# A change to a kernel

A Trainium2 kernel in Tile. Each change is traced through the code before it is run; then its result is given, and at the end why.

## The inputs

From the reference program:

~~~python
D_MODEL = 1024
BATCH = 1
SEQ = 1024
DEPTH = 1
EPS = 1e-6
POOL_WINDOWS = (2, 4, 8, 16)
N_POOL_GROUPS = len(POOL_WINDOWS)
POOL_WIDTH = D_MODEL // 2
POOL_GC = POOL_WIDTH // N_POOL_GROUPS
HEAD_DIM = 64
N_Q_HEADS = (D_MODEL // 2) // HEAD_DIM
N_KV_HEADS = 2
GROUP = N_Q_HEADS // N_KV_HEADS
ATTN_WIDTH = N_Q_HEADS * HEAD_DIM
KV_WIDTH = N_KV_HEADS * HEAD_DIM
WINDOW = 128
BLOCK = 128
NEG_INF = -1e30
ROPE_THETA = 500000.0
ROT_DIM = HEAD_DIM // 4
N_BRANCHES = 2
GATE_WIDTH = N_BRANCHES * D_MODEL
IN_SPLITS = (POOL_WIDTH, POOL_WIDTH + ATTN_WIDTH, POOL_WIDTH + ATTN_WIDTH + KV_WIDTH,
             POOL_WIDTH + ATTN_WIDTH + 2 * KV_WIDTH)
IN_WIDTH = POOL_WIDTH + ATTN_WIDTH + 2 * KV_WIDTH + GATE_WIDTH
D_FF = 4 * D_MODEL
kernel_name = "hybrid_pool_swa_sink_gated_block"
_drawn_inputs = setup_inputs
def setup_inputs(seed: int = 0) -> dict:
    key = jax.random.key(seed)
    ks = jax.random.split(key, 16)
    nrm = jax.random.normal
    f32 = jnp.float32
    def gain(k):
        return 1.0 + 0.1 * nrm(k, (DEPTH, D_MODEL), f32)
    return {
        "x": nrm(ks[0], (BATCH, SEQ, D_MODEL), f32),
        "g_mix_pre": gain(ks[1]),
        "w_in": nrm(ks[2], (DEPTH, D_MODEL, IN_WIDTH), f32) * D_MODEL ** -0.5,
        "b_in": 0.02 * nrm(ks[3], (DEPTH, IN_WIDTH), f32),
        "w_pool": nrm(ks[4], (DEPTH, N_POOL_GROUPS, POOL_GC, POOL_GC), f32) * POOL_GC ** -0.5,
        "pool_scale": 1.0 + 0.1 * nrm(ks[5], (DEPTH, POOL_WIDTH), f32),
        "attn_sinks": 0.5 * nrm(ks[6], (DEPTH, N_Q_HEADS), f32),
        "w_branch_pool": nrm(ks[7], (DEPTH, POOL_WIDTH, D_MODEL), f32) * POOL_WIDTH ** -0.5,
        "w_branch_attn": nrm(ks[8], (DEPTH, ATTN_WIDTH, D_MODEL), f32) * ATTN_WIDTH ** -0.5,
        "w_out": nrm(ks[9], (DEPTH, D_MODEL, D_MODEL), f32) * D_MODEL ** -0.5,
        "g_mix_post": gain(ks[10]),
        "g_mlp_pre": gain(ks[11]),
        "w_up": nrm(ks[12], (DEPTH, D_MODEL, D_FF), f32) * D_MODEL ** -0.5,
        "w_down": nrm(ks[13], (DEPTH, D_FF, D_MODEL), f32) * D_FF ** -0.5,
        "g_mlp_post": gain(ks[14]),
    }
def setup_inputs(seed=0):
    import zlib
    import numpy as np
    out = dict(_drawn_inputs(seed))
    spreads = {}
    factors = {'b_in': 3.3, 'attn_sinks': 8.0}
    for name, (base, spread) in spreads.items():
        noise = np.random.default_rng([zlib.crc32(name.encode()), seed]).standard_normal(out[name].shape)
        drawn = base * np.exp(spread * noise) if base else spread * noise
        out[name] = __import__('jax').numpy.asarray(drawn.astype(out[name].dtype))
    for name, factor in factors.items():
        out[name] = (out[name] * factor).astype(out[name].dtype)
    return out
~~~

## The kernel

This version passes the check below. Parts that the changes do not touch are left out, as marked.

~~~python
import numpy as np
from contextlib import ExitStack
import concourse.bass as bass
import concourse.tile as tile
from concourse import mybir
from concourse._compat import with_exitstack
F32 = mybir.dt.float32
F32R = mybir.dt.float32r
AF = mybir.ActivationFunctionType
ALU = mybir.AluOpType
AX = mybir.AxisListType
P = 128
S = 1024
D = 1024
NT = S // P
NK = D // P
EPS = 1e-6
NEG = -1e30
WINDOWS = (2, 4, 8, 16)
NH = 8
HD = 64
ROT = 16
THETA = 500000.0
F = 4096
NF = F // P
HEAD_ORDER = (0, 4, 1, 5, 2, 6, 3, 7)
PASSES = ((0, 0), (0, 1), (1, 0))
C_ID = 0
C_MASK = C_ID + P
C_COS = C_MASK + 2 * P
C_SIN = C_COS + NT * 8
C_CNT = C_SIN + NT * 8
C_N = C_CNT + 16
V_G = 0
V_BU = V_G + 8
V_BG = V_BU + 4
V_PS = V_BG + 16
V_GM = V_PS + 4
V_N = V_GM + 8
@with_exitstack
def block_kernel(ctx: ExitStack, tc, xt, x, consts, vecs, sinks, b_qkv, g_post, g_mlp_post,
                 w_qkv, w_u, w_g, w_pool, w_bp, w_ba, w_o, w_up, w_dn, x1_dram, spill, y_dram, wbp_dram, f_dram, r_dram, out):
    nc = tc.nc
    act, dve, pool, pe = nc.scalar, nc.vector, nc.gpsimd, nc.tensor
    cp = ctx.enter_context(tc.tile_pool(name="cp", bufs=1))
    bcp = ctx.enter_context(tc.tile_pool(name="bcp", bufs=2))
    st = ctx.enter_context(tc.tile_pool(name="st", bufs=3))
    wp = ctx.enter_context(tc.tile_pool(name="wp", bufs=6))
    sp = ctx.enter_context(tc.tile_pool(name="sp", bufs=3))
    psa_pool = tc.tile_pool(name="psa", bufs=1, space=bass.MemoryType.PSUM)
    psum = {"pool": psa_pool.__enter__(), "bufs": {"sc": 1, "at": 3, "mm": 3}}
    z_dram, u_dram = (spill[i:j] for i, j in ((0, 16), (16, 20)))
    cnt = [0]
    def nm(s):
        cnt[0] += 1
        return f"{s}_{cnt[0]}"
    def stage(shape):
        return st.tile([P] + shape, F32, tag="st", name=nm("st"))
    def wslot(shape):
        return wp.tile([P] + shape, F32R, tag="wh", name=nm("wh"))
    yp_pool = tc.tile_pool(name="yy", bufs=4, side="right")
    yy = yp_pool.__enter__()
    ga_ = ctx.enter_context(tc.tile_pool(name="ga", bufs=6))
    ap_pool = tc.tile_pool(name="ap", bufs=1)
    ap_ = ap_pool.__enter__()
    def at(tag, bufs, shape, dt=F32):
        return ap_.tile([P] + shape, dt, tag=tag, name=nm(tag), bufs=bufs)
    def bank(tag, shape=None):
        return psum["pool"].tile([P] + (shape or [512]), F32, tag=tag, name=nm(tag), bufs=psum["bufs"][tag])
    def small(n=8, tag="sm"):
        return sp.tile([P, n], F32, tag=tag, name=nm(tag))
    def flat(t):
        return t.rearrange("p a b -> p (a b)")
    def f32(ap):
        return ap.bitcast(F32)
    def split(hi, lo, src, eng=dve, first=None):
        if first is None:
            act.copy(hi, src)
        else:
            first.tensor_copy(hi, src)
        eng.tensor_tensor(lo, src, f32(hi), ALU.subtract)
# ... lines 82 to 96 left out
    ROOT_D = D ** -0.5
# ... lines 98 to 114 left out
    cst = cp.tile([P, C_N], F32, name="cst")
    vec = cp.tile([P, V_N], F32, name="vec")
    ssq = cp.tile([P, NT], F32, name="ssq")
    ms1 = cp.tile([P, NT], F32, name="ms1")
    eps_y = cp.tile([P, NT], F32, name="eps_y")
    cp.tile([P, 40], F32, name="room")
    snk = cp.tile([P, NH], F32, name="snk")
    nsnk = cp.tile([P, NH], F32, name="nsnk")
    r1 = cp.tile([P, NT], F32, name="r1")
    eps = cp.tile([P, 1], F32, name="eps")
    dve.memset(eps, EPS)
    pad = sp.tile([P, 32], F32, name="pad", bufs=1)
    dve.memset(pad, NEG)
    ws_first = stage([768])
    nc.scalar.dma_start(ws_first[:, :512], w_qkv[0][:, :512])
    warm = small(1, "warm")
    act.activation(warm, eps, AF.Identity)
    ident = cst[:, C_ID:C_ID + P]
    from_prev = cst[:, C_MASK:C_MASK + P].bitcast(mybir.dt.uint32)
    own_t = cst[:, C_MASK + P:C_MASK + 2 * P]
    neg = pad[:, :1]
    def bcast(src, n):
        t = bcp.tile([P, 1024], F32, tag="bc", name=nm("bc"))
        nc.sync.dma_start(t[:, :n], src.unsqueeze(0).broadcast_to([P, n]))
        return t
    xpool = tc.tile_pool(name="xp", bufs=16, side="right", reuse_waits="tile")
    xp = xpool.__enter__()
    xs_ = []
    wq, wkv = [], []
    zeros = xp.tile([P, 2, 512], F32R, tag="x", name="zeros")
    dve.memset(f32(zeros[:, 0, :]), 0.0)
    def mm_q(n, k, bq):
        for j, (xh, h) in enumerate(PASSES):
            pe.matmul(bq, xs_[k][n // 4][:, xh, n % 4 * P:(n % 4 + 1) * P], wq[k][:, h, :],
                      start=k == 0 and j == 0, stop=k == NK - 1 and j == 2)
    def bkv_of(n):
        return bkv[n // 2 * 2][:, n % 2, :] if n < 4 else bkv[n][:, 0, :]
    def mm_kv(n, k, joint=False):
        for j, (xh, h) in enumerate(PASSES):
            pe.matmul(bkv_of(n), xs_[k][n // 4][:, xh, n % 4 * P:(n % 4 + 1) * P],
                      wkv[k // 2][:, h, k % 2, :], start=k == 0 and j == 0 and not (joint and n % 2),
                      stop=k == NK - 1 and j == 2 and not (joint and n % 2 == 0))
    bq01 = bank("sc", [2, 512])
    bq = {0: bq01[:, 0, :], 1: bq01[:, 1, :], 2: bank("mm"), 3: bank("mm")}
# ... lines 159 to 162 left out
    def token_square(n):
        t = at("s8", 3, [D])
        nc.sync.dma_start(t, x[n])
        act.activation(t, t, AF.Square, accum_out=ssq[:, n:n + 1])
    def cast_x(t, xs, gk, c, o):
        d = slice(c.start - o, c.stop - o)
        act.activation(t[:, 0, d], xs[:, c], AF.Identity, scale=gk)
        dve.scalar_tensor_tensor(t[:, 1, d], xs[:, c], gk, f32(t[:, 0, d]), ALU.mult, ALU.subtract)
    QUARTER, FIRST, SECOND = slice(0, 128), slice(0, 512), slice(512, 1024)
    REST = slice(128, 512)
    owed_x = []
    for k in range(NK):
        xs = at("s4", 4, [S])
        ws = stage([768]) if k else ws_first
        if k == 0:
            nc.sync.dma_start(vec, vecs)
# ... lines 179 to 187 left out
        if k < 2:
            owed_x.append((k, xs))
        elif k == 2:
            for k_, x_ in owed_x:
                nc.sync.dma_start(x_[:, SECOND], xt[k_][:, SECOND])
        halves_ = [xp.tile([P, 2, 512], F32R, tag="x", name=nm("x")) for _ in range(2)]
        gk = vec[:, V_G + k:V_G + k + 1]
        q = wslot([2, 512]) if k < 6 else ga_.tile([P, 2, 512], F32R, tag="ga", name=nm("wq"))
        if k % 2 == 0:
            wkv.append(ga_.tile([P, 2, 2, 256], F32R, tag="ga", name=nm("wkv")))
        kv = wkv[-1]
        xs_.append(halves_)
        if k == 0:
            split(q[:, 0, :], q[:, 1, :], ws[:, :512])
# ... lines 202 to 213 left out
        if k >= 2:
            token_square(k - 2)
        wq.append(q)
        for n in range(4):
            mm_q(n, k, bq[n])
# ... lines 219 to 231 left out
    def pre_qkv(n):
        tf = yy.tile([P, 1024], F32, tag="y", name=nm("y")) if n in (2, 3) else at("qkv", 3, [1024])
# ... lines 234 to 242 left out
        b = sp.tile([P, 10, 2, 8], F32, tag="rb", name=nm("rb"), bufs=1)
# ... lines 244 to 249 left out
    def split_v(src, tag, bufs):
        t = at(tag, bufs, [2, 2, HD], F32R)
        split(t[:, :, 0, :], t[:, :, 1, :], src, pool, pool)
        return t.rearrange("p a l d -> p a (l d)")
# ... lines 254 to 278 left out
    SCALE = HD ** -0.5
    def wide(ap):
        return ap.unsqueeze(1).unsqueeze(1).broadcast_to([P, 2, 2, P])
# ... lines 282 to 299 left out
    def score_prev(n, g):
        s4, other = prev.pop((n, g))
        dve.copy_predicated(s4, wide(from_prev), other)
    def softmax_max(n):
        s8 = scores[n].rearrange("p a b k -> p (a b) k")
        nmx, es, den = (sp.tile([P, NH], F32, tag=t, name=nm(t)) for t in ("nmx", "es", "den"))
        dve.tensor_reduce(nmx, s8, AX.X, ALU.max)
        dve.scalar_tensor_tensor(nmx, nmx, -SCALE, nsnk, ALU.mult, ALU.min)
        dve.tensor_tensor(es, snk, nmx, ALU.add)
        soft[n] = s8, nmx, es, den
    def softmax_exp(n, heads):
        s8, nmx, es, den = soft[n]
        if heads[0] == 0:
            act.activation(es, es, AF.Exp)
        for h in heads:
            act.activation(s8[:, h], s8[:, h], AF.Exp, scale=SCALE, bias=nmx[:, h:h + 1], accum_out=den[:, h:h + 1])
    def softmax_scale(n):
        s8, nmx, es, den = soft.pop(n)
        dve.tensor_tensor(den, den, es, ALU.add)
        dve.reciprocal(den, den)
        dve.tensor_tensor(s8, s8, den.unsqueeze(2).broadcast_to([P, NH, P]), ALU.mult)
    probs = {}
    def attend_t(n):
        s8 = scores.pop(n)
        pt = [at("s4", 4, [NH, P], F32R) for _ in range(2)]
        for kv in range(2):
            b = bank("at", [4, P])
            for m in range(4):
                pe.transpose(b[:, m], s8[:, kv, m], ident)
            split(*(t[:, 4 * kv:4 * kv + 4] for t in pt), b)
        probs[n] = pt, None
    def attend_own(n):
        if n:
            pt = probs[n][0]
            pc = [at("s4", 4, [NH, P], F32R) for _ in range(2)]
            for t, s in zip(pc, pt):
                dve.tensor_tensor(t, f32(s), own_t.unsqueeze(1).broadcast_to([P, NH, P]), ALU.mult)
            probs[n] = pt, pc
    def attend_v(n):
        pt, pc = probs.pop(n)
        yt = yy.tile([P, 2, 4, P], F32, tag="y", name=nm("yt"))
# ... lines 341 to 352 left out
    rb = bcp.tile([P, 1024], F32, tag="bc", name="rb_all")
    def make_rb():
        nc.sync.dma_start(r_dram.rearrange("n p -> p n"), r1)
        nc.sync.dma_start(rb, r_dram.rearrange("n p -> (n p)").unsqueeze(0).broadcast_to([P, S]))
    def load_w(src, shape):
        ws = stage(shape)
        nc.sync.dma_start(ws, src)
        hi, lo = wslot(shape), wslot(shape)
        split(hi, lo, ws)
        return hi, lo
    def mm_fm(bs, whi, wlo, rhs, nk):
        for k in range(nk):
            for th in range(2):
                for hl in range(2):
                    pe.matmul(bs[th], whi[:, k, :], rhs(k, hl, th), start=k == 0 and hl == 0, stop=False)
            for th in range(2):
                pe.matmul(bs[th], wlo[:, k, :], rhs(k, 0, th), start=False, stop=k == nk - 1)
    def xr(k, hl, th):
        return xs_[k][th][:, hl, :]
    OPERAND = {1: "B11", 2: "B21", 3: "B22", 4: "T4", 5: "T1", 6: "T2", 7: "T3"}
    class Pairs:
        def __init__(self, src, big, result, close_first, close0, close1):
            self.src, self.big, self.result = src, big, result
            self.close_first, self.close0, self.close1 = close_first, close0, close1
            self.X = {n: [None] * 4 for n in OPERAND.values()}
            self.raw, self.w, self.sums, self.f0, self.b1 = {}, {}, {}, {}, {}
        def sum_tile(self, p):
            return ga_.tile([P, 2, 4, P], F32, tag="ga", name=nm("ws"))
        def load(self, f, t=None):
            t = stage([NK, P]) if t is None else t
            nc.sync.dma_start(t, self.src[f])
            self.raw[f] = t
        def operand(self, p, i, place=None):
            r0, r1_ = self.raw[2 * p], self.raw.get(2 * p + 1)
            if i in (5, 6, 3):
                if p not in self.sums:
                    self.sums[p] = self.sum_tile(p)
                    dve.tensor_tensor(self.sums[p][:, 0], r1_[:, :4], r1_[:, 4:], ALU.add)
                src, s2 = self.sums[p][:, 0], self.sums[p][:, 1]
                if i == 6:
                    dve.tensor_tensor(s2, src, r0[:, :4], ALU.subtract)
                    src = s2
                elif i == 3:
                    src = r0[:, 4:]
                    dve.tensor_tensor(src, src, s2, ALU.subtract)
            elif i == 7:
                src = r0[:, :4]
                dve.tensor_tensor(src, r0[:, :4], r1_[:, :4], ALU.subtract)
            else:
                src = r0[:, :4] if i == 1 else r0[:, 4:] if i == 2 else r1_[:, 4:]
            if place is None:
                place = self.big if i in (5, 6, 7) and p else wslot
            t = place([2, 4, P])
            split(t[:, 0], t[:, 1], src)
            self.w[p, i] = t
        def prepare(self, p):
            self.load(2 * p)
            self.operand(p, 1)
            self.operand(p, 2)
        def mm(self, b, p, i, kts=range(4), after=False):
            w, xo = self.w[p, i], self.X[OPERAND[i]]
            for kt in kts:
                for j, (wh, xh) in enumerate(PASSES):
                    pe.matmul(b, w[:, wh, kt, :], xo[kt][:, xh, :], start=not after and kt == 0 and j == 0,
                              stop=kt == 3 and j == 2, skip_group_check=after)
        def m1(self, p, b, f=None):
            self.b1[p] = b
            self.mm(b, p, 1)
            self.f0[p] = self.result() if f is None else f
            act.copy(self.f0[p][:, 512:], b)
        def m2(self, p):
            b = self.b1.pop(p)
            self.mm(b, p, 2, after=True)
            self.close_first(self.f0[p][:, :512], b)
        def rest(self, p, f1, b6, b7, b5, done=(), then=None, b4=None):
            f0 = self.f0.pop(p)
            u2 = f0[:, 512:]
            if 6 not in done:
                self.mm(b6, p, 6)
            dve.tensor_tensor(u2, u2, b6, ALU.add)
            if p in self.b1:
                self.f0[p] = f0
                self.m2(p)
            if 7 not in done:
                self.mm(b7, p, 7)
            v7 = f1[:, 512:] if b4 is None else f1[:, :512]
            dve.tensor_tensor(v7, u2, b7, ALU.add)
            if then:
                then()
            self.mm(b5, p, 5)
            dve.tensor_tensor(f1[:, 512:], v7, b5, ALU.add)
            if b4 is None:
                self.mm(b7, p, 4, after=True)
                dve.tensor_tensor(f1[:, :512], u2, b7, ALU.add)
            else:
                self.mm(b4, p, 4)
                dve.tensor_tensor(v7, v7, b4, ALU.add)
            self.close1(2 * p + 1, f1)
            self.mm(b5, p, 3, after=True)
            dve.tensor_tensor(u2, u2, b5, ALU.add)
            self.close0(2 * p, f0)
    wu, wb = {}, {}
    late, todo = [], []
    def flush(todo):
        while todo:
            todo.pop(0)()
    def ar(shape):
        return ga_.tile([P] + shape, F32R, tag="ga", name=nm("ar"))
    def load_wb(gi):
        ws = flat(yy.tile([P, 2, 512], F32, tag="y", name=nm("wb")))
        nc.sync.dma_start(ws, w_bp[gi])
        def part(dj):
            if dj == 0:
                wb[gi] = wslot([D]), wslot([D])
            sl = slice(dj * 512, (dj + 1) * 512)
            hi, lo = (t[:, sl] for t in wb[gi])
            sc = vec[:, V_PS + gi:V_PS + gi + 1]
            act.activation(hi, ws[:, sl], AF.Identity, scale=sc)
            dve.scalar_tensor_tensor(lo, ws[:, sl], sc, f32(hi), ALU.mult, ALU.subtract)
        for dj in range(2):
            todo.append(lambda dj=dj: part(dj))
    def ripe():
        if todo and not held[0]:
            todo.pop(0)()
    def product(p, i):
# ... lines 478 to 486 left out
        if i == 1:
            gt.f0[p] = ga_.tile([P, S], F32, tag="ga", name=nm("f"))
# ... lines 489 to 493 left out
    def wb_half(gi, dj):
        if dj == 0:
            wt[gi] = ga_.tile([P, D], F32, tag="ga", name=nm("wt"))
# ... lines 497 to 506 left out
    wt, wpts, held = {}, [], [False]
    def x_tile(shape):
        return xp.tile([P] + shape, F32R, tag="x", name=nm("ws"))
    def others():
# ... lines 511 to 537 left out
        wpt = bcp.tile([P, 2, 4, P], F32R, tag="bc", name="wpt")
        wpts.append(wpt)
        todo.insert(0, lambda: split(wpt[:, 0], wpt[:, 1], wps))
        def ask(p):
            todo.append(lambda: gt.operand(p, 1, ar if p % 2 else wslot))
            todo.append(lambda: gt.operand(p, 2, x_tile if p < 6 else ar))
        gt.load(4)
        for p in range(8):
# ... lines 546 to 551 left out
            if p < 5:
                gt.load(2 * p + 6)
            if gi not in wb:
                flush(todo)
            yield from wb_half(gi, dj)
            yield from product(p, 2)
    def release():
        held[0] = False
        ripe()
    stream = others()
    owed = [0.0]
    def fill(t):
        owed[0] += t
        while owed[0] > 0:
            c = next(stream, None)
            if c is None:
                owed[0] = 0.0
                return
            owed[0] -= c
# ... lines 571 to 585 left out
    def y_place():
        return flat(yy.tile([P, 2, 512], F32, tag="y", name=nm("t")))
    def gate_close(m, f):
        act.activation(f, f, AF.Sigmoid, bias=vec[:, V_BG + m:V_BG + m + 1])
        nc.scalar.dma_start(z_dram[m], f)
    def gate_close0(m, f):
        gate_close1(m, f)
    def gate_close1(m, f):
        dve.tensor_tensor(f, f, rb, ALU.mult)
        gate_close(m, f)
    def gate_result():
        return flat(yy.tile([P, 2, 512], F32, tag="y", name=nm("z")))
    gt = Pairs([w_g[m] for m in range(16)] + [w_u[m] for m in range(4)], ar, gate_result, None, gate_close0, gate_close1)
    raw_x = {}
    def load_x(kt, place):
        for k in (kt, 4 + kt):
            t = place()
            nc.sync.dma_start(t, xt[k])
            raw_x.setdefault(kt, []).append(t)
    def build_gate(kt, place):
        ab = raw_x.pop(kt)
# ... lines 607 to 622 left out
    def u_sums(p):
        r0, r1_ = gt.raw[2 * p], gt.raw[2 * p + 1]
        t = gt.sums[p] = gt.sum_tile(p)
        dve.tensor_tensor(t[:, 0], r1_[:, :4], r1_[:, 4:], ALU.add)
        dve.tensor_tensor(t[:, 1], t[:, 0], r0[:, :4], ALU.subtract)
        dve.tensor_tensor(r0[:, :4], r0[:, :4], r1_[:, :4], ALU.subtract)
        dve.tensor_tensor(r0[:, 4:], r0[:, 4:], t[:, 1], ALU.subtract)
    def u_split(p, products, place):
        r0, r1_, t = gt.raw[2 * p], gt.raw[2 * p + 1], gt.sums[p]
        src = {6: t[:, 1], 7: r0[:, :4], 5: t[:, 0], 4: r1_[:, 4:], 3: r0[:, 4:]}
        for i in products:
            w = gt.w[p, i] = place([2, 4, P])
            split(w[:, 0], w[:, 1], src[i])
    LOW, HIGH = range(4), range(4, 8)
    with tc.manual_schedule(engines={mybir.EngineType.PE, mybir.EngineType.DVE, mybir.EngineType.Activation}):
# ... lines 638 to 668 left out
        for n in range(NT):
# ... lines 670 to 693 left out
            if n == 5:
                load_x(0, lambda: at("qkv", 3, [S]))
            elif n == 6:
                t0 = build_gate(0, lambda: xp.tile([P, 2, 512], F32R, tag="x", name=nm("T")))
                next(t0)
            elif n == 7:
                next(t0)
                gt.prepare(8)
                gt.load(17)
                load_x(1, y_place)
            held[0] = True
# ... lines 705 to 708 left out
        gt.load(19, ga_.tile([P, NK, P], F32, tag="ga", name=nm("wr")))
        fill(1e3)
        u_sums(8)
        u_split(8, (6, 7, 5), ar)
    ap_pool.__exit__(None, None, None)
    psa_pool.__exit__(None, None, None)
    psum["pool"] = ctx.enter_context(tc.tile_pool(name="ps", bufs=4, space=bass.MemoryType.PSUM,
                                                reuse_waits="tile"))
    psum["bufs"] = {"at": 4, "mm": 4}
    gp_pool = tc.tile_pool(name="gp", bufs=17, reuse_waits="tile")
    gp = gp_pool.__enter__()
    def g32(shape):
        return gp.tile([P] + shape, F32, tag="g", name=nm("g"))
    def gr(shape):
        return gp.tile([P] + shape, F32R, tag="g", name=nm("gr"))
    def u_close(p, f1, b6, b7, b5, b4):
        u2 = gt.f0[p][:, 512:]
        dve.tensor_tensor(u2, u2, b6, ALU.add)
        dve.tensor_tensor(f1[:, :512], u2, b7, ALU.add)
        dve.tensor_tensor(f1[:, 512:], f1[:, :512], b5, ALU.add)
        dve.tensor_tensor(f1[:, :512], f1[:, :512], b4, ALU.add)
        nc.scalar.dma_start(u_dram[2 * p - 15], f1)
    def u_last(p, b5):
        f0 = gt.f0.pop(p)
        dve.tensor_tensor(f0[:, 512:], f0[:, 512:], b5, ALU.add)
        nc.scalar.dma_start(u_dram[2 * p - 16], f0)
    def b32(shape):
        return bcp.tile([P] + shape, F32, tag="bc", name=nm("f"))
    with tc.manual_schedule(engines={mybir.EngineType.PE, mybir.EngineType.DVE, mybir.EngineType.Activation,
                                     mybir.EngineType.SP}):
        gt.m1(8, bank("mm"), b32([S]))
        load_x(2, lambda: g32([S]))
        u_sums(9)
        u_split(8, (4,), wslot)
        gt.m1(9, bank("mm"))
        u_split(9, (6, 7, 5), gr)
        u_split(9, (4,), wslot)
        for p in (8, 9):
            b = gt.b1.pop(p)
            gt.mm(b, p, 2, after=True)
            act.copy(gt.f0[p][:, :512], b)
        ub = {8: [bank("at") for _ in range(4)], 9: [bank("mm") for _ in range(4)]}
        def u_products(kt):
            for p in (8, 9):
                for i, b in zip((6, 7, 5, 4), ub[p]):
                    gt.mm(b, p, i, (kt,))
        u_products(0)
        for kt in (1, 2, 3):
            if kt == 1:
                load_x(3, y_place)
            for _ in build_gate(kt, lambda: gr([2, 512])):
                pass
            if kt == 1:
                for p in (8, 9):
                    u_split(p, (3,), wslot)
            elif kt == 2:
                gt.load(0)
                gt.load(1)
            u_products(kt)
        gt.operand(0, 6)
        uf = [gate_result() for _ in range(2)]
        u_close(8, uf[0], *ub[8])
        gt.f0[0] = gate_result()
        nc.sync.dma_start(gt.f0[0], z_dram[0])
        u_close(9, uf[1], *ub[9])
        gt.mm(ub[8][2], 8, 3, after=True)
        gt.operand(0, 7)
        gt.mm(ub[9][2], 9, 3, after=True)
        u_last(8, ub[8][2])
        gt.load(2)
        gt.load(3, g32([NK, P]))
        u_last(9, ub[9][2])
    asp = [[None, None], [None, None]]
    def load_attn():
        for kh in range(2):
            for th in range(2):
                ws = stage([2, 512])
                nc.sync.dma_start(ws, y_dram[th][:, 2 * kh:2 * kh + 2])
                hi = xp.tile([P, 2, 512], F32R, tag="x", name=nm("yahi"))
                lo = xp.tile([P, 2, 512], F32R, tag="x", name=nm("yalo"))
                split(hi, lo, ws)
                asp[th][kh] = (hi, lo)
    for p in range(8):
        if p + 1 < 8:
            gt.f0[p + 1] = gate_result()
            nc.sync.dma_start(gt.f0[p + 1], z_dram[2 * p + 2])
        if p > 1:
            gt.load(2 * p)
            gt.load(2 * p + 1, g32([NK, P]) if p > 2 else None)
        for i in (6, 7, 5, 4, 3) if p else (5, 4, 3):
            gt.operand(p, i)
        tag = "at" if p % 2 == 0 else "mm"
        gt.rest(p, gate_result(), bank(tag), bank(tag), bank(tag), then=load_attn if p == 7 else None,
                b4=None if p else bank("mm"))
    zg = {}
    def gate_pair(base, j):
        zg[base, j] = [g32([2, 512]) for _ in range(2)]
        for th, t in enumerate(zg[base, j]):
            nc.sync.dma_start(t, z_dram[base + 2 * j:base + 2 * j + 2, :, th * 512:(th + 1) * 512]
                              .rearrange("m p n -> p m n"))
    def branch(w, rhs, base, m):
        if m % 2 == 0:
            gate_pair(base, m // 2)
        z = zg[base, m // 2]
        whi, wlo = load_w(w, [4, P])
        bs = [bank("mm"), bank("mm")]
        mm_fm(bs, whi, wlo, rhs, 4)
        for th in range(2):
            dve.tensor_tensor(z[th][:, m % 2], z[th][:, m % 2], bs[th], ALU.mult)
    def pool_part(gi):
        u = yy.tile([P, S], F32, tag="y", name=nm("d"))
        nc.sync.dma_start(u, u_dram[gi])
        for _ in pool_in(gi, u, y_place):
            pass
        hi = xp.tile([P, S], F32R, tag="x", name=nm("yphi"))
        lo = xp.tile([P, S], F32R, tag="x", name=nm("yplo"))
        split(hi, lo, u)
        ysp[gi] = hi, lo
    gop, wop = {}, {}
    def split_pairs(srcs, place, behind=None):
        ops = [(place([2, 512]), place([2, 512])) for _ in srcs]
        for hi, _ in ops if behind else ():
            pool.tensor_copy(hi[:, 0, :1], behind[:, 0, :1])
        for (hi, lo), t in zip(ops, srcs):
            split(hi, lo, t)
        return ops
    W_Q = {(a, b): w_o[4 * b:4 * b + 4, :, 512 * a:512 * a + 512] for a in range(2) for b in range(2)}
    def wo_load(quad, place, behind=None):
        ts = [place([2, 512]) for _ in range(2)]
        for t in ts if behind else ():
            pool.tensor_copy(t[:, 0, :1], behind[:, 0, :1])
        for j, t in enumerate(ts):
            nc.sync.dma_start(t, W_Q[quad][2 * j:2 * j + 2].rearrange("k p n -> p k n"))
        return ts
    def wo_add(ts, quad):
        for j, t in enumerate(ts):
            pool.dma_start(t, W_Q[quad][2 * j:2 * j + 2].rearrange("k p n -> p k n"), accum_op=ALU.add)
    def a32(shape):
        return ga_.tile([P] + shape, F32, tag="ga", name=nm("s1"))
    def bc32(shape):
        return bcp.tile([P] + shape, F32, tag="bc", name=nm("s3"))
    ysp = {}
    for m in range(8):
        branch(w_ba[m], lambda k, hl, th: asp[th][k // 2][hl][:, k % 2, :], 8, m)
        if m == 4:
            sums = wo_load((1, 0), a32, zg[8, 2][1])
            wo_add(sums, (1, 1))
        if m in (1, 2, 4, 5):
            pool_part({1: 1, 2: 0, 4: 2, 5: 3}[m])
    def merge(j):
        for z, zp in zip(zg[8, j], zg.pop((0, j))):
            dve.tensor_tensor(z, z, zp, ALU.add)
    def merged(kh, th):
        return [zg[8, 2 * kh + j][th] for j in range(2)]
    def x_place(shape):
        return xp.tile([P] + shape, F32R, tag="x", name=nm("wo"))
    b11, b12 = merged(0, 1), merged(0, 0)
    for m in range(8):
        branch(wbp_dram[m], lambda k, hl, th: ysp[k][hl][:, th * 512:(th + 1) * 512], 0, m)
        if m == 4:
            s3 = wo_load((1, 0), bc32, zg[0, 2][1])
            wo_add(s3, (0, 0))
        if m % 2:
            merge(m // 2)
        if m == 0:
            wop[1] = split_pairs(wo_load((0, 0), stage), x_place)
        elif m == 2:
            wop[5] = split_pairs(sums, x_place, zg[0, 1][1])
            wo_add(sums, (0, 0))
        elif m in (4, 6):
            j = m // 2 - 2
            gop.setdefault(1, []).extend(split_pairs(b11[j:j + 1], gr))
            dve.tensor_tensor(b11[j], b11[j], b12[j], ALU.subtract)
    gop[5] = split_pairs(b11, ar)
    xpool.__exit__(None, None, None)
    xqpool = tc.tile_pool(name="xq", bufs=4, side="right", reuse_waits="tile")
    xq = xqpool.__enter__()
    opool = tc.tile_pool(name="wo", bufs=12, side="right", reuse_waits="tile")
    wo = opool.__enter__()
    def o_place(shape):
        return wo.tile([P] + shape, F32R, tag="wo", name=nm("wo"))
    def xq_tile(shape, dt=F32R, name="x1"):
        return xq.tile([P] + shape, dt, tag="x1", name=nm(name))
    def yy_tile(shape, dt=F32R, name="x1"):
        return yy.tile([P] + shape, dt, tag="y", name=nm(name))
    def mean_sq(src_halves, junk_halves):
        a = small(2, "sq")
        for i in range(2):
            act.activation(junk_halves[i], src_halves[i], AF.Square, scale=ROOT_D, accum_out=a[:, i:i + 1])
        b = small()[:, :1]
        dve.tensor_scalar(b, a[:, 0:1], EPS, None, ALU.add)
        r = small(1, "rr")
        rsqrt_sum(r, a[:, 1:2], b)
        return r
    def halves(t):
        return t[:, :512], t[:, 512:]
    hs = [None] * NT
    def wo_mm(i, bs, after=False, blocks=()):
        for t in range(4):
            for kt in range(4):
                for j, (gh, wh) in enumerate(PASSES):
                    pe.matmul(bs[t], gop[i][kt // 2][gh][:, kt % 2, t * P:(t + 1) * P], wop[i][kt // 2][wh][:, kt % 2],
                              start=not after and kt == 0 and j == 0, stop=kt == 3 and j == 2, skip_group_check=after)
                if (t, kt) in blocks:
                    build_first(*blocks[t, kt])
            yield t
    def out_post(n, second):
        t = hs[n]
        src = t[:, :512], second
        xs = stage([D])
        nc.sync.dma_start(xs, x[n])
        r = mean_sq(src, (junk_o, junk_o))
        for dj in range(2):
            sl = slice(dj * 512, (dj + 1) * 512)
            dve.scalar_tensor_tensor(t[:, sl], src[dj], r, gpost_b[:, sl], ALU.mult, ALU.mult)
        dve.tensor_tensor(xs, xs, t, ALU.add)
        nc.sync.dma_start(x1_dram[n], xs)
        act.activation(t, xs, AF.Identity, scale=r1[:, n:n + 1])
    def square_x1(n):
        t = stage([D])
        nc.sync.dma_start(t, x1_dram[n])
        act.activation(t, t, AF.Square, scale=ROOT_D, accum_out=ms1[:, n:n + 1])
    def close_eps():
        dve.tensor_scalar(ms1, ms1, EPS, None, ALU.add)
        dve.tensor_tensor(eps_y, r1, r1, ALU.mult)
        dve.tensor_tensor(eps_y, eps_y, ms1, ALU.mult)
        dve.tensor_tensor(eps_y, eps_y, eps_y, ALU.mult)
        dve.tensor_scalar(eps_y, eps_y, EPS, None, ALU.mult)
    def gain(k):
        return vec[:, V_GM + k:V_GM + k + 1]
    def split_gain(t, src, k):
        act.activation(t[:, 0, :], src, AF.Identity, scale=gain(k))
        dve.scalar_tensor_tensor(t[:, 1, :], src, gain(k), f32(t[:, 0, :]), ALU.mult, ALU.subtract)
    raw = [None] * 4
    def tr_block(th, k, tag="at"):
        b = bank(tag, [4, P])
        for i in range(4):
            pe.transpose(b[:, i, :], hs[4 * th + i][:, k * P:(k + 1) * P], ident)
        return flat(b)
    def build_first(kt, h):
        if h == 0:
            raw[kt] = ga_.tile([P, 2, 512], F32, tag="ga", name=nm("raw"))
        k = 4 * h + kt
        b = tr_block(0, k, "at" if h else "mm")
        t = gr([2, 512])
        split_gain(t, b, k)
        act.activation(raw[kt][:, h, :], b, AF.Identity, scale=gain(k))
        X["B21" if h else "B11"][kt] = t
    def build_second(kt):
        b12, b22 = tr_block(1, kt), tr_block(1, 4 + kt)
        tmp = g32([2, 512])
        r11, r21 = raw[kt][:, 0, :], raw[kt][:, 1, :]
        t3, t2 = tmp[:, 0, :], tmp[:, 1, :]
        act.activation(t3, b12, AF.Identity, scale=gain(kt))
        dve.scalar_tensor_tensor(r11, b12, gain(kt), r11, ALU.mult, ALU.subtract)
        dve.scalar_tensor_tensor(t2, b22, gain(4 + kt), r11, ALU.mult, ALU.subtract)
        dve.scalar_tensor_tensor(t3, b22, gain(4 + kt), t3, ALU.mult, ALU.subtract)
        t = ar([2, 512])
        split_gain(t, b22, 4 + kt)
        X["B22"][kt] = t
        second_parts(kt, (("T2", t2), ("T3", t3)))
        dve.tensor_tensor(r21, r21, t2, ALU.subtract)
    def second_parts(kt, parts):
        for name, src in parts:
            t = (xq_tile([2, 512], name=name) if kt == 0 else
                 fp.tile([P, 2, 512], F32R, tag="T", name=nm(name)))
            split(t[:, 0, :], t[:, 1, :], src)
            X[name][kt] = t
    def build_third(kt):
        second_parts(kt, (("T1", raw[kt][:, 0, :]), ("T4", raw[kt][:, 1, :])))
    def up_close_first(f, b):
        act.activation(f, b, AF.Relu)
    f_odd = {}
    def up_close0(m, f):
        act.activation(f[:, 512:], f[:, 512:], AF.Relu)
        act.activation(f, f, AF.Square)
        def store():
            g = f_odd.pop(m + 1)
            t = g32([2, 512])
            s4 = bcp.tile([P, 1024], F32, tag="bc", name=nm("s4"))[:, :512]
            dve.tensor_tensor(t[:, 0, :], f[:, 512:], g[:, 512:], ALU.add)
            dve.tensor_tensor(t[:, 1, :], t[:, 0, :], f[:, :512], ALU.subtract)
            dve.tensor_tensor(f[:, 512:], f[:, :512], f[:, 512:], ALU.subtract)
            dve.tensor_tensor(s4, g[:, :512], t[:, 1, :], ALU.subtract)
            fd = f_dram[m // 2]
            q = nc.sync if m < NF - 2 else nc.scalar
            q.dma_start(fd[:, 4:6, :], t)
            q.dma_start(fd[:, 0:2, :], f.rearrange("p (a b) -> p a b", b=512))
            q.dma_start(fd[:, 6, :], s4)
        stores.append(store)
    stores = []
    def flush():
        while stores:
            stores.pop()()
    def up_close1(m, f):
        act.activation(f, f, AF.Relu)
        act.activation(f, f, AF.Square)
        f_odd[m] = f
        nc.scalar.dma_start(f_dram[m // 2][:, 2:4, :], f.rearrange("p (a b) -> p a b", b=512))
    def up_big(shape):
        return yy_tile(shape, name="wx")
    class UpPairs(Pairs):
        def sum_tile(self, p):
            return bcp.tile([P, 2, 4, P], F32, tag="bc", name="ws_first") if p == 0 else super().sum_tile(p)
    up = UpPairs(w_up, up_big, lambda: g32([S]), up_close_first, up_close0, up_close1)
    X = up.X
    X4, Y4 = [bank("at") for _ in range(4)], [bank("mm") for _ in range(4)]
    b21, b22 = merged(1, 1), merged(1, 0)
    for n in range(4, NT):
        hs[n] = yy_tile([D], F32)
    for t in wo_mm(1, X4):
        act.copy(hs[4 + t][:, :512], X4[t])
    for p_, q_ in zip(b11, b22):
        dve.scalar_tensor_tensor(p_, p_, -1.0, q_, ALU.mult, ALU.subtract)
    gop[6] = split_pairs(b11, gr)
    wop[6] = split_pairs(sums, wslot)
    wo_add(sums, (0, 1))
# ... lines 1026 to 1029 left out
    for p_, q_ in zip(b12, b22):
        dve.tensor_tensor(p_, q_, p_, ALU.subtract)
    gop[7] = split_pairs(b12, gr)
    wop[7] = split_pairs(s3, o_place)
    gpost_b = bcast(g_post, D)
    act.activation(gpost_b[:, :512], gpost_b[:, :512], AF.Identity, scale=-0.5)
    act.activation(gpost_b[:, 512:], gpost_b[:, 512:], AF.Identity, scale=0.5)
    junk_o = bcp.tile([P, 1024], F32, tag="bc", name="junk_o")[:, :512]
# ... lines 1038 to 1043 left out
    gop[2] = split_pairs(b21, ar)
    wop[2] = split_pairs(wo_load((0, 1), stage), gr)
    for p_, q_ in zip(b11, b21):
        dve.scalar_tensor_tensor(p_, p_, -1.0, q_, ALU.mult, ALU.subtract)
    gop[4] = split_pairs(b11, gr)
    wop[4] = split_pairs(wo_load((1, 1), stage), gr)
    for p in range(3):
        up.prepare(p)
# ... lines 1052 to 1062 left out
    for t in (3,):
        out_post(4 + t, X4[t])
    opool.__exit__(None, None, None)
    fpool = tc.tile_pool(name="fp", bufs=12, side="right", reuse_waits="tile")
    fp = fpool.__enter__()
    NP = NF // 2
    NF0 = 7
    A_OF = {1: 0, 7: 1, 2: 2, 4: 3, 5: 4, 6: 5, 3: 6}
    B_OF = {"B11": (0, 0), "B12": (0, 1), "B21": (1, 0), "B22": (1, 1)}
    NS = NF // 4
# ... lines 1073 to 1075 left out
    def f_block(c, s_):
        return f_rows[s_, c]
    def w_block(name, s_):
        h, dj = B_OF[name]
        return w_rows[s_, h][:, :, dj * 512:(dj + 1) * 512]
    for p in range(3, NF0):
        up.load(2 * p, fp.tile([P, NK, P], F32, tag="T", name=nm("wr")))
    for p in (3, 4):
        for i in (1, 2):
            up.operand(p, i)
    up.load(0)
    up.load(1)
    def first_kt(kt):
        up.mm(b6, 0, 6, (kt,))
        up.mm(b7, 0, 7, (kt,))
# ... lines 1091 to 1121 left out
        up.operand(0, i)
    first_kt(2)
    up.m2(6)
    first_kt(3)
    def load_pair(p):
        up.load(2 * p)
        up.load(2 * p + 1, g32([NK, P]))
    load_pair(1)
    up.rest(0, bcp.tile([P, S], F32, tag="bc", name="f1_first"), b6, b7, bank("at"), done=(6, 7),
            b4=bank("mm"))
    for p in range(1, NP):
        first = p < NF0
        for i in (6, 7, 5, 4, 3) if first else (1, 6, 2, 7, 5, 4, 3):
            up.operand(p, i)
        tag = "at" if p % 2 == 0 else "mm"
        if p == NP - 1:
            for s_, (ft, wt) in ((0, (stage([2, 512]), stage([2, 512]))), (1, (stage([2, 512]), g32([2, 512]))),
                                 (2, (g32([2, 512]), g32([2, 512])))):
                nc.sync.dma_start(ft, f_block(A_OF[1], s_))
                nc.sync.dma_start(wt, w_block("B11", s_))
                early_raw[s_] = ft, wt
            fo = wslot([2, 512]), wslot([2, 512])
            split(*fo, early_raw[0][0])
            wo_ = gr([2, 512]), gr([2, 512])
            split(*wo_, early_raw[0][1])
            opers[1, 0] = fo, wo_
# ... lines 1148 to 1155 left out
        flush()
        up.rest(p, g32([S]), bank(tag), bank(tag), bank(tag))
    flush()
    gfin_b = bcast(g_mlp_post, D)
    act.activation(gfin_b, gfin_b, AF.Identity, scale=-0.5)
    fpool.__exit__(None, None, None)
    gp_pool.__exit__(None, None, None)
    xqpool.__exit__(None, None, None)
    yp_pool.__exit__(None, None, None)
    rpool = tc.tile_pool(name="rp", bufs=24, side="right", reuse_waits="tile")
    rp = rpool.__enter__()
    dl = ctx.enter_context(tc.tile_pool(name="dl", bufs=16, reuse_waits="tile"))
    def acc4(name):
        return [dl.tile([P, 512], F32, tag="acc", name=nm(name), bufs=16) for _ in range(4)]
    def raw_tile():
        return dl.tile([P, 2, 512], F32, tag="raw", name=nm("raw"), bufs=4)
    sq = sp.tile([P, 2, NT], F32, tag="fsq", name="fsq", bufs=1)
    rr = sp.tile([P, NT], F32, tag="frr", name="frr", bufs=1)
    junk = dl.tile([P, 512], F32, tag="junk", name="junk", bufs=1)
    res, xf = {}, {}
    def resident(name, s_):
        t = rp.tile([P, 2, 512], F32, tag="w", name=nm(name))
        nc.sync.dma_start(t, w_block(name, s_))
        res[name, s_] = t
    def streamed(name, s_):
        t = raw_tile()
        nc.sync.dma_start(t, w_block(name, s_))
        return t
    def operands(i, s_):
        if i == 1 and s_ in early_raw:
            ft, wt = early_raw[s_]
        else:
            ft = raw_tile()
            nc.sync.dma_start(ft, f_block(A_OF[i], s_))
            if i == 1:
                resident("B11", s_)
                if s_ - 3 in early_raw:
                    resident("B11", s_ - 3)
                wt = res["B11", s_]
            elif i == 5:
                resident("B12", s_)
                wt = res["B11", s_]
                dve.tensor_tensor(wt, res["B12", s_], wt, ALU.subtract)
            elif i == 2:
                wt = streamed("B21", s_)
            elif i == 3:
                wt = res["B22", s_]
            elif i == 6:
                resident("B22", s_)
                wt = res["B11", s_]
                dve.tensor_tensor(wt, res["B22", s_], wt, ALU.subtract)
            elif i == 7:
                wt = res["B12", s_]
                dve.tensor_tensor(wt, res["B22", s_], wt, ALU.subtract)
            else:
                wt = streamed("B21", s_)
                dve.tensor_tensor(wt, wt, res["B11", s_], ALU.subtract)
        fo = wslot([2, 512]), wslot([2, 512])
        split(*fo, ft)
        wo_ = ar([2, 512]), ar([2, 512])
        split(*wo_, wt)
        opers[i, s_] = fo, wo_
    def down_mm(i, s_, bs, after, order):
        for s2, k2, t in order:
            fo, wo_ = opers[i, s2]
            for j, (fh, wh) in enumerate(PASSES):
                pe.matmul(bs[t], fo[fh][:, k2, t * P:(t + 1) * P], wo_[wh][:, k2, :],
                          start=not after and s2 == 0 and k2 == 0 and j == 0,
                          stop=s2 == NS - 1 and k2 == 1 and j == 2, skip_group_check=after)
    def fin_sq(n, dj, v):
        act.activation(junk, v, AF.Square, scale=ROOT_D, accum_out=sq[:, dj, n:n + 1])
    def fin_gain(dj, o, v):
        dve.tensor_tensor(o, v, gfin_b[:, dj * 512:(dj + 1) * 512], ALU.mult)
    def fin_half(n, dj, v):
        fin_sq(n, dj, v)
        fin_gain(dj, v, v)
    def load_x1(n):
        t = rp.tile([P, 2, 512], F32, tag="w", name=nm("xf"))
        nc.sync.dma_start(flat(t), x1_dram[n])
        xf[n] = t
    def add_eps(ns, dj):
        dve.tensor_tensor(sq[:, dj, ns], sq[:, dj, ns], eps_y[:, ns], ALU.add)
    def fin_out(n, hv):
        for dj in (1, 0):
            o = xf[n][:, dj, :]
            dve.scalar_tensor_tensor(o, hv[dj][n % 4], rr[:, n:n + 1], o, ALU.mult, ALU.add)
            (nc.scalar if dj and n == NT - 1 else nc.sync).dma_start(out[n][:, dj * 512:(dj + 1) * 512], o)
    PRODUCTS = (1, 5, 6, 3, 7, 2, 4)
    LATE = 3
# ... lines 1245 to 1247 left out
    AHEAD = 2
    for j in range(1, AHEAD):
        operands(*steps[j])
    for j, (i, s_) in enumerate(steps):
        if j + AHEAD < len(steps):
            operands(*steps[j + AHEAD])
        if s_ == 0 and i in (1, 5, 2):
# ... lines 1255 to 1293 left out
        if i == 7:
            add_eps(slice(4, NT), 1)
            for n in range(NT):
                load_x1(n)
    rpool.__exit__(None, None, None)
def _layout(inputs):
    a = {k: np.asarray(v) for k, v in inputs.items()}
    f = np.float32
    c = np.ascontiguousarray
    w_in, b_in = a["w_in"][0], a["b_in"][0]
    q = w_in[:, 512:1024].reshape(D, NH, HD)[:, HEAD_ORDER, :].reshape(D, 512)
    bq = b_in[512:1024].reshape(NH, HD)[list(HEAD_ORDER)].reshape(512)
    def fm(w, nm_):
        kk = w.shape[0] // P
        return c(w.reshape(kk, P, nm_, P).transpose(2, 1, 0, 3))
    x = a["x"][0]
    consts = np.zeros((P, C_N), f)
    consts[:, C_ID:C_ID + P] = np.eye(P, dtype=f)
    consts[:, C_MASK:C_MASK + P] = np.triu(np.ones((P, P), f), 1)
    consts[:, C_MASK + P:C_MASK + 2 * P] = np.triu(np.ones((P, P), f))
    inv = f(THETA) ** (-np.arange(0, ROT, 2, dtype=f) / f(ROT))
    ang = np.arange(S, dtype=f)[:, None] * inv[None, :].astype(f)
    for col, t in ((C_COS, np.cos(ang)), (C_SIN, np.sin(ang))):
        consts[:, col:col + NT * 8] = t.reshape(NT, P, 8).transpose(1, 0, 2).reshape(P, NT * 8)
    consts[:, C_CNT:C_CNT + 16] = (f(1.0) / np.arange(1, 17, dtype=f))[None, :]
    vecs = np.concatenate([
        a["g_mix_pre"][0].reshape(8, P).T,
        b_in[:512].reshape(4, P).T,
# ... lines 1322 to 1344 left out
def kernel(**inputs):
# ... lines 1346 to 1349 left out
    for name, arr in _layout(inputs):
        arrays[f"in_{name}_dram"] = np.ascontiguousarray(arr)
        args.append(nc.dram_tensor(f"in_{name}_dram", arr.shape, F32, kind="ExternalInput").ap())
    x1 = nc.dram_tensor("x1_dram", (NT, P, D), F32, kind="Internal").ap()
    spill = nc.dram_tensor("spill_dram", (20, P, S), F32, kind="Internal").ap()
    yd = nc.dram_tensor("y_dram", (2, P, 4, 512), F32, kind="Internal").ap()
    wbp = nc.dram_tensor("wbp_dram", (8, P, 4, P), F32, kind="Internal").ap()
    fd = nc.dram_tensor("f_dram", (NF // 2, P, 7, 512), F32, kind="Internal").ap()
    rd = nc.dram_tensor("r_dram", (NT, P), F32, kind="Internal").ap()
    out = nc.dram_tensor("out_0_dram", (NT, P, D), F32, kind="ExternalOutput").ap()
# ... lines 1360 to 1364 left out
~~~

## The check

Each version is built for the chip and then run in the instruction-level simulator with its race detector on. The run must end, and the outputs must be finite and agree with the reference within bounds. A version can fail by a data race, a semaphore race, a deadlock, NaN or inf, wrong values, a read of memory that it has not written, or a refusal by the build. The simulator fills memory that was never written with NaN and refuses most reads of bytes that still belong to an earlier tile. Tile gives a tile its slot at its first write; tiles of one tag take their slots in the order in which the code first writes them, while other ready work may be reordered; a deadlock over slots is found when the kernel is built.

## Change 1, to the kernel above

~~~diff
--- before.py
+++ after.py
@@ -61,10 +61,18 @@
     yp_pool = tc.tile_pool(name="yy", bufs=4, side="right")
     yy = yp_pool.__enter__()
     ga_ = ctx.enter_context(tc.tile_pool(name="ga", bufs=6))
+    gp_pool = tc.tile_pool(name="gp", bufs=14, reuse_waits="tile")
+    gp = gp_pool.__enter__()
     ap_pool = tc.tile_pool(name="ap", bufs=1)
     ap_ = ap_pool.__enter__()
     def at(tag, bufs, shape, dt=F32):
+        if np.prod(shape) == 1024:
+            return gp.tile([P] + shape, dt, tag="g", name=nm(tag))
         return ap_.tile([P] + shape, dt, tag=tag, name=nm(tag), bufs=bufs)
+    def g32(shape):
+        return gp.tile([P] + shape, F32, tag="g", name=nm("g"))
+    def gr(shape):
+        return gp.tile([P] + shape, F32R, tag="g", name=nm("gr"))
     def bank(tag, shape=None):
         return psum["pool"].tile([P] + (shape or [512]), F32, tag=tag, name=nm(tag), bufs=psum["bufs"][tag])
     def small(n=8, tag="sm"):
@@ -715,12 +723,10 @@
     psum["pool"] = ctx.enter_context(tc.tile_pool(name="ps", bufs=4, space=bass.MemoryType.PSUM,
                                                 reuse_waits="tile"))
     psum["bufs"] = {"at": 4, "mm": 4}
-    gp_pool = tc.tile_pool(name="gp", bufs=17, reuse_waits="tile")
-    gp = gp_pool.__enter__()
-    def g32(shape):
-        return gp.tile([P] + shape, F32, tag="g", name=nm("g"))
-    def gr(shape):
-        return gp.tile([P] + shape, F32R, tag="g", name=nm("gr"))
+    g3_pool = tc.tile_pool(name="g3", bufs=3, reuse_waits="tile")
+    g3_ = g3_pool.__enter__()
+    def g3(shape, dt=F32):
+        return g3_.tile([P] + shape, dt, tag="g3", name=nm("g3"))
     def u_close(p, f1, b6, b7, b5, b4):
         u2 = gt.f0[p][:, 512:]
         dve.tensor_tensor(u2, u2, b6, ALU.add)
@@ -741,7 +747,7 @@
         u_sums(9)
         u_split(8, (4,), wslot)
         gt.m1(9, bank("mm"))
-        u_split(9, (6, 7, 5), gr)
+        u_split(9, (6, 7, 5), lambda shape: g3(shape, F32R))
         u_split(9, (4,), wslot)
         for p in (8, 9):
             b = gt.b1.pop(p)
@@ -776,7 +782,7 @@
         gt.mm(ub[9][2], 9, 3, after=True)
         u_last(8, ub[8][2])
         gt.load(2)
-        gt.load(3, g32([NK, P]))
+        gt.load(3, g3([NK, P]))
         u_last(9, ub[9][2])
     asp = [[None, None], [None, None]]
     def load_attn():
@@ -794,7 +800,7 @@
             nc.sync.dma_start(gt.f0[p + 1], z_dram[2 * p + 2])
         if p > 1:
             gt.load(2 * p)
-            gt.load(2 * p + 1, g32([NK, P]) if p > 2 else None)
+            gt.load(2 * p + 1, g3([NK, P]) if p > 2 else None)
         for i in (6, 7, 5, 4, 3) if p else (5, 4, 3):
             gt.operand(p, i)
         tag = "at" if p % 2 == 0 else "mm"
@@ -802,7 +808,7 @@
                 b4=None if p else bank("mm"))
     zg = {}
     def gate_pair(base, j):
-        zg[base, j] = [g32([2, 512]) for _ in range(2)]
+        zg[base, j] = [(g3 if (base, j) == (0, 3) else g32)([2, 512]) for _ in range(2)]
         for th, t in enumerate(zg[base, j]):
             nc.sync.dma_start(t, z_dram[base + 2 * j:base + 2 * j + 2, :, th * 512:(th + 1) * 512]
                               .rearrange("m p n -> p m n"))
@@ -956,7 +962,7 @@
         X["B21" if h else "B11"][kt] = t
     def build_second(kt):
         b12, b22 = tr_block(1, kt), tr_block(1, 4 + kt)
-        tmp = g32([2, 512])
+        tmp = g3([2, 512])
         r11, r21 = raw[kt][:, 0, :], raw[kt][:, 1, :]
         t3, t2 = tmp[:, 0, :], tmp[:, 1, :]
         act.activation(t3, b12, AF.Identity, scale=gain(kt))
@@ -1010,7 +1016,11 @@
     class UpPairs(Pairs):
         def sum_tile(self, p):
             return bcp.tile([P, 2, 4, P], F32, tag="bc", name="ws_first") if p == 0 else super().sum_tile(p)
-    up = UpPairs(w_up, up_big, lambda: g32([S]), up_close_first, up_close0, up_close1)
+    made = []
+    def up_result():
+        made.append(0)
+        return (g3 if len(made) == 7 else g32)([S])
+    up = UpPairs(w_up, up_big, up_result, up_close_first, up_close0, up_close1)
     X = up.X
     X4, Y4 = [bank("at") for _ in range(4)], [bank("mm") for _ in range(4)]
     b21, b22 = merged(1, 1), merged(1, 0)
@@ -1125,7 +1135,7 @@
     first_kt(3)
     def load_pair(p):
         up.load(2 * p)
-        up.load(2 * p + 1, g32([NK, P]))
+        up.load(2 * p + 1, g3([NK, P]))
     load_pair(1)
     up.rest(0, bcp.tile([P, S], F32, tag="bc", name="f1_first"), b6, b7, bank("at"), done=(6, 7),
             b4=bank("mm"))
@@ -1135,7 +1145,7 @@
             up.operand(p, i)
         tag = "at" if p % 2 == 0 else "mm"
         if p == NP - 1:
-            for s_, (ft, wt) in ((0, (stage([2, 512]), stage([2, 512]))), (1, (stage([2, 512]), g32([2, 512]))),
+            for s_, (ft, wt) in ((0, (stage([2, 512]), stage([2, 512]))), (1, (stage([2, 512]), g3([2, 512]))),
                                  (2, (g32([2, 512]), g32([2, 512])))):
                 nc.sync.dma_start(ft, f_block(A_OF[1], s_))
                 nc.sync.dma_start(wt, w_block("B11", s_))
@@ -1159,6 +1169,7 @@
     gfin_b = bcast(g_mlp_post, D)
     act.activation(gfin_b, gfin_b, AF.Identity, scale=-0.5)
     fpool.__exit__(None, None, None)
+    g3_pool.__exit__(None, None, None)
     gp_pool.__exit__(None, None, None)
     xqpool.__exit__(None, None, None)
     yp_pool.__exit__(None, None, None)
~~~

### Trace

**1. The diff, hunk by hunk.**
- Hunk 1: pool `gp` (tag `g`, 14 slots of 4 KiB) opens before `ap`. `at()` sends every 1024-element tile (in the printed lines `s8`, `s4`, `qkv`) to it. `g32` and `gr` move up.
- Hunk 2: the 17-slot `gp` is replaced by `g3` (3 slots, tag `g3`).
- Hunks 3 to 6: `u_split(9, (6,7,5))`, `gt.load(3)`, the odd gate loads for p > 2 and gate pair (0, 3) move to `g3`.
- Hunk 7: `tmp` of `build_second` moves to `g3`.
- Hunk 8: `up_result` takes `g3` for its 7th call only, otherwise `g`.
- Hunks 9 and 10: the odd raw tile of `load_pair` and one `early_raw` tile move to `g3`.
- Hunk 11: `g3_pool` exits before `gp_pool`.

**2. Pool order and names.** On the left side the order is `ga`, `gp`, `ap`. `ap` exits, `g3` opens, then `g3` exits and `gp` exits, so the stack is last-in first-out. `g32` and `gr` are defined before their first call. `g3` is defined before `u_split(9, ...)`, and the name `g3_` differs from `g3`. `np.prod([2, 2, HD])` is 256, so `split_v` stays in `ap`. `made` is a fresh list. No name is read before it is set.

**3. Space.** In the later phase 14 + 3 = 17 slots, the same 68 KiB as before. In the first phase `s8`, `s4` and `qkv` held 3 + 4 + 3 = 10 visible slots and `gp` now holds 14, which is 56 KiB. The remaining tags of `ap` are in left-out lines (`post_qkv`), so the total cannot be formed.

**4. First phase: can the merged tag block?** The old tags allowed 3 + 4 + 3 = 10 visible live tiles. The new tag allows 14 and keeps one order of first writes, the code's. In a manual schedule the listed engines each follow that order anyway. Any further 1024-element tag in left-out lines cannot be counted. The printed lines show no cycle.

**5. Gate phase.** `load_x(2)` puts 2 tiles in `g`. `build_gate` for kt = 1, 2, 3 needs T1 to T4 per kt, at most 12 if every one uses its place, giving 14. `build_gate` is partly left out, so 12 is an upper estimate. `g3` holds products 6, 7 and 5 of pair 9, last read in `u_products(3)`. `gt.load(3, g3(...))` comes after that call, so its slot frees. For p = 3 to 7 each odd load is consumed by `gt.operand(p, i)` in the same iteration, so 3 slots suffice.

**6. Branch phase.** Gate pairs (8, 0..3) hold 8 tiles of `g`. At m = 4 of the second loop, pairs (0, 0) and (0, 1) are merged and gone, while (0, 2) holds 2 and `gop[1]` takes 2, giving 12. At m = 6, (0, 3) is in `g3`, (0, 2) is merged, and `g` holds 8 + 4 = 12. `gop[6]` comes after `wo_mm(1, X4)` in the code, so `gop[1]` can leave first: 12 again. The later `wo_mm` calls are left out, so the exact peak there is not settled.

**7. Up phase: who lives in `g` when `up.rest(0, ...)` runs?** `build_first` makes `t = gr([2, 512])` and stores it in `X["B21" if h else "B11"][kt]`. With kt = 0..3 and h = 0, 1 that is 8 tiles. `OPERAND` maps products 1 and 2 to B11 and B21, and for p ≥ 7 the loop still prepares products 1 and 2, so these 8 tiles stay live almost to the last pair.
For `first = p < NF0`, with `NF0 = 7`, the loop prepares only (6, 7, 5, 4, 3). Pairs 0 to 6 therefore had `m1` beforehand, and each has its `f0`. `m1` takes `self.result()` unless an `f` is passed. With seven `result()` calls, six tiles are in `g` and the seventh, for pair 6 if in order, is in `g3`. Then `g` holds 8 + 6 = 14: full.

**8. What is the next first write to `g`?** `up.rest(0, bcp.tile(...))` takes its `f1` from `bcp`. `up_close0(0, f)` only appends `store`. At p = 1, after the operands, `flush()` runs it:
`t = g32([2, 512])`
`dve.tensor_tensor(t[:, 0, :], f[:, 512:], g[:, 512:], ALU.add)`
Here `f` is `f0[0]`, one of the 14. It is read by this instruction, by the next ones, and by `q.dma_start(fd[:, 0:2, :], f...)`, so it cannot leave before `t` is written. `t` needs a 15th slot.

**9. Can another tile leave first?** The 8 `X` tiles are read by pairs 7 and later. `f0[1]` is read by `up.rest(1, g32([S]), ...)` and then by its own `store`. The `f1` of that `rest` and the `t` of that `store` are later tiles of tag `g`, first written after the waiting `t`. `f0[2]` to `f0[5]` are further on. The free slots of `g3` do not serve tag `g`. So `t` waits for tiles whose release lies behind `t`.
The old count was 8 + 7 + the odd raw tile of pair 1 + `t` = 17, exactly the old pool. The new split put `f0[6]` and the raw tile in `g3` and left `t` without a slot.

**10. Does this depend on left-out `m1` calls?** Suppose pair 0 got a place of its own. The 7th `result()` is then pair 7's, and `f0[1]` to `f0[6]` are all in `g`. The store for pair 0 needs 8 + 6 + 1 = 15. With seven results as in step 7, the next store alone, at p = 2, would find 8 + `f0[1..5]` 5 + `f1` of pair 1 (`g32([S])`, read as `g` by the store) + `t` = 15. Only several results placed elsewhere in unseen lines would avoid this.

**11. Remaining places.** `tmp` of `build_second` is temporary. `load_pair` with `f0[6]` uses 2 of 3 slots. The `early_raw` tile comes when `f0[6]` is long gone. The new tiles are SBUF tiles of the same shape and types as before, so every operand stays legal, and each is written before it is read.

**12. Weighing.** Possible but unformed: first-phase space and slot peaks in left-out lines. Firmly counted: tag `g` needs 15 slots of 14 at the first `store` after `up.rest(0)`, and no release can come before it on any order of ready work. The build should find that cycle over slots. The forecast is a deadlock.

Verdict before the run: it deadlocks (chance of passing: 13 in 100).

### Result

The version deadlocked.

~~~text
DeadlockException: Deadlock detected!
Tile g_887_5145 (needed by I-5147, InstTensorTensor from kernel.py::995) is waiting for a slot of tag 'g' of pool 'gp' (bufs=14); all of that tag's slots are held by g_811_4667, g_817_4700, g_823_4733, g_825_4748, g_833_4814, g_844_4866, gr_774_4520, gr_785_4558, gr_788_4574, gr_791_4591, gr_813_4674, gr_815_4683, gr_819_4707, gr_821_4716.
Tile wh_925_5455 (needed by I-5456, InstTensorCopy from kernel.py::86) is waiting for a slot of tag 'wh' of pool 'wp' (bufs=6); all of that tag's slots are held by wh_883_5134, wh_884_5138, wh_897_5241, wh_898_5245, wh_911_5348, wh_912_5352.
Tile g3_943_5574 (needed by I-5575, InstDMACopy from kernel.py::391) is waiting for a slot of tag 'g3' of pool 'g3' (bufs=3); all of that tag's slots are held by g3_857_4948, g3_914_5357, g3_928_5464.
Tile st_944_5576 (needed by I-5577, InstDMACopy from kernel.py::935) is waiting for a slot of tag 'st' of pool 'st' (bufs=3); all of that tag's slots are held by st_913_5355, st_927_5462, st_942_5572.
Tile mm_948_5589 (needed by I-5592, InstMatmult from kernel.py::424) is waiting for a slot of tag 'mm' of pool 'ps' (bufs=4); all of that tag's slots are held by mm_891_5156, mm_892_5157, mm_919_5370, mm_920_5371.
If the tiles on a line above must be live at the same time, raise bufs= for their tag or give some of them another tag.
  line 1371, in kernel: with tile.TileContext(nc) as tc:
~~~

## Trying a fix

Steps 7 to 9 found this: `g_887_5145` is the first store's `t`; the eight `gr_` holders are X, the six `g_` holders `f0[0]` to `f0[5]`. Step 10's next store needs 15 too. Both need a slot outside `g`; `g3` rotates short-lived raw tiles beside `f0[6]`.

~~~diff
--- before.py
+++ after.py
@@ -991,5 +991,5 @@
         def store():
             g = f_odd.pop(m + 1)
-            t = g32([2, 512])
+            t = (g3 if m < 4 else g32)([2, 512])
             s4 = bcp.tile([P, 1024], F32, tag="bc", name=nm("s4"))[:, :512]
             dve.tensor_tensor(t[:, 0, :], f[:, 512:], g[:, 512:], ALU.add)
~~~

Stores 0 and 1 now ask nothing of `g`, which peaks at 14. Store 2 finds 8 + 4 + 1 tiles and takes the last slot. In `g3`, `f0[6]` leaves two slots for raw tiles and `t`; each raw tile is consumed by earlier operands. Space is unchanged. The last pair's `early_raw` and `wo_` tiles likely reach 14 beside X and pair 14's results, with releases resting on left-out lines. That is the main risk; passing is favoured. Chance of passing: 69 in 100.

The patched version passed the check.

The run confirms that both shortages are gone and that the unseen last pairs fit; it was not on a chip. The patch cures the fault and keeps the change. While `f0[6]` is live, the first two `t` tiles and the odd raw tiles share two `g3` slots. "each raw tile is consumed by earlier operands" likely fails for pair 2's, whose operands follow store 0. That load and the holders' identities were guesses at left-out lines.

## Why change 1 failed

The rule, from the stated check: tiles of one tag are first written in code order, so a tile that waits for a slot deadlocks when every holder is freed only by the waiting tile's own first write or by work that must come after it. Before the change, one pool of 17 slots served the results, the odd raw tile and `t` together. The cycle is found while the kernel is built.

On a chip. The build stops while the instructions are being ordered, so no program exists and nothing reaches a chip.

The trace in hindsight. The forecast of a deadlock was right. Steps 7 to 9 decided it, and the message's holders agree with their count.

One detail of step 9 is false: the odd raw tile of pair 1 need not be live when `t` is written, because the operands of pair 1, which come before `flush()` in the code, are its last readers. The numbers in the tile names suggest that the raw tile in the sum of 17 is that of pair 2, likely loaded in the lines left out before `flush()`. The forecast does not rest on it, since that tile is in `g3`. In step 8, "only appends `store`" is false too: `up_close0` first issues two activations on `f`. They take no slot of `g`, so the count stands.

Step 7 inferred the seven earlier `m1` results from `first = p < NF0`, since those calls are left out; the holders support it. Step 5's 12 tiles for `build_gate` also lean on unprinted lines. The patched version keeps the rest of the change, so the doubts of steps 3, 4 and 6 about space and slot peaks are settled for the build. Step 10's second shortage, at p = 2, is met by the same line, since m = 2 also takes `g3`.

To carry over. When a tag loses slots or tiles move between tags, even with the same slot total, count the live tiles of each tag separately at every phase, including tiles made inside deferred closures such as `store`, and check that the holders are not all freed only by work that must come after the waiting tile's first write, or by that write itself.
